# A change to a kernel

A Trainium2 kernel in Tile for eight cores. Each change is traced through the code before it is run; then its result is given, and at the end why.

## The inputs

From the reference program:

~~~python
D_MODEL = 1024
BATCH = 1
SEQ = 1024
DEPTH = 1
CHUNK = 64
N_META = 16
Q_BLOCK = 128
EPS = 1e-6
NEG_INF = -1e30
ROPE_BASE = 10000.0
FOX_HEADS = 8
FOX_HEAD_DIM = D_MODEL // (2 * FOX_HEADS)
FOX_WIDTH = FOX_HEADS * FOX_HEAD_DIM
MLA_HEADS = 8
MLA_NOPE_DIM = 64
MLA_ROPE_DIM = 32
MLA_V_DIM = D_MODEL // (2 * MLA_HEADS)
MLA_Q_RANK = D_MODEL // 4
MLA_KV_RANK = D_MODEL // 8
MLA_QK_DIM = MLA_NOPE_DIM + MLA_ROPE_DIM
MLA_WIDTH = MLA_HEADS * MLA_V_DIM
D_MIX = FOX_WIDTH + MLA_WIDTH
IN_SPLITS = (FOX_WIDTH, FOX_WIDTH, FOX_WIDTH, FOX_HEADS, FOX_WIDTH,
             MLA_Q_RANK, MLA_KV_RANK, MLA_ROPE_DIM, MLA_WIDTH)
D_IN = sum(IN_SPLITS)
kernel_name = "hybrid_fox_mla_parallel_heads"
_drawn_inputs = setup_float32
def setup_float32(seed: int = 0) -> dict:
    key = jax.random.key(0)
    ks = jax.random.split(key, 14)
    n = jax.random.normal
    f32 = jnp.float32
    return {
        "x": n(ks[0], (BATCH, SEQ, D_MODEL), f32),
        "meta": n(ks[1], (N_META, D_MODEL), f32),
        "norm_pre": 1.0 + 0.05 * n(ks[2], (DEPTH, D_MODEL), f32),
        "norm_post": 1.0 + 0.05 * n(ks[3], (DEPTH, D_MODEL), f32),
        "w_in": n(ks[4], (DEPTH, D_MODEL, D_IN), f32) * D_MODEL ** -0.5,
        "b_f": 2.0 + 0.5 * n(ks[5], (DEPTH, FOX_HEADS), f32),
        "q_norm": 1.0 + 0.05 * n(ks[6], (DEPTH, MLA_Q_RANK), f32),
        "w_uq": n(ks[7], (DEPTH, MLA_Q_RANK, MLA_HEADS * MLA_QK_DIM), f32) * MLA_Q_RANK ** -0.5,
        "kv_norm": 1.0 + 0.05 * n(ks[8], (DEPTH, MLA_KV_RANK), f32),
        "w_ukv": n(ks[9], (DEPTH, MLA_KV_RANK, MLA_HEADS * (MLA_NOPE_DIM + MLA_V_DIM)), f32) * MLA_KV_RANK ** -0.5,
        "w_out": n(ks[10], (DEPTH, D_MIX, D_MODEL), f32) * D_MIX ** -0.5,
    }
def setup_float32(seed=0):
    import zlib
    import numpy as np
    out = dict(_drawn_inputs(seed))
    spreads = {}
    factors = {'q_norm': 5.054, 'kv_norm': 3.14}
    for name, (base, spread) in spreads.items():
        noise = np.random.default_rng([zlib.crc32(name.encode()), seed]).standard_normal(out[name].shape)
        drawn = base * np.exp(spread * noise) if base else spread * noise
        out[name] = __import__('jax').numpy.asarray(drawn.astype(out[name].dtype))
    for name, factor in factors.items():
        out[name] = (out[name] * factor).astype(out[name].dtype)
    return out
def setup_inputs():
    return {k: jnp.asarray(v).astype(jnp.bfloat16) for k, v in setup_float32(0).items()}
~~~

## The kernel

This version passes the check below.

~~~python
import numpy as np
import ml_dtypes
from concourse import mybir
import concourse.bass as bass
from concourse.masks import make_identity
BF = mybir.dt.bfloat16
F32 = mybir.dt.float32
A = mybir.AluOpType
AF = mybir.ActivationFunctionType
X = mybir.AxisListType.X
PSUM = bass.MemoryType.PSUM
NEG = -1e30
EPS = 1e-6
def input_shard_spec():
    return {}
def _consts():
    p = np.arange(128)
    bf = ml_dtypes.bfloat16
    triS = np.where(p[None, :] > p[:, None], NEG, 0.0)
    triT = triS.T
    mlaS = np.where((p[None, :] >= 64) & (p[:, None] < 64), NEG, 0.0)
    mlaT = mlaS.T
    upper = (p[:, None] <= p[None, :])
    group = ((p[:, None] % 32) == (p[None, :] % 32))
    metacol = (p < 16)[:, None]
    cb = np.concatenate([triS, triT, mlaS, mlaT, upper, group, metacol], axis=1).astype(bf)
    pos = np.concatenate([np.arange(1024) + 16, np.minimum(p, 15)]).astype(np.float32)
    inv = np.float32(10000.0) ** (-np.arange(0, 32, 2, dtype=np.float32) / np.float32(32))
    ang = pos[:, None] * inv[None, :].astype(np.float32)
    rope = np.concatenate([np.cos(ang), np.sin(ang)], axis=1).astype(np.float32)
    return cb, rope
def kernel(tc, ins, outs):
    nc = tc.nc
    cb_np, rope_np = _consts()
    ALL = [list(range(8))]
    x = ins["x"][0]
    w_in = ins["w_in"][0].rearrange("(k p) c -> p k c", p=128)
    nc.scalar.preload_act_table_set("natural_log_exp_and_others")
    with tc.tile_pool(name="sb", bufs=1) as pool, \
            tc.tile_pool(name="rot", bufs=3) as rot, \
            tc.tile_pool(name="pp", bufs=1, space=PSUM) as pp, \
            tc.manual_schedule():
        def bank(tag, bufs, dt=F32, n=512):
            return pp.tile([128, n], dt, name=tag, tag=tag, bufs=bufs)
        def col(ap, n):
            return ap.rearrange("p (k o) -> p k o", o=1).broadcast_to([128, ap.shape[1], n])
        junkw = pool.tile([128, 512], BF, name="junkw")
        nc.vector.memset(junkw[:].bitcast(F32), 0.0)
        xT = pool.tile([128, 8, 1024], BF, name="xT")
        xTm = pool.tile([128, 8, 128], BF, name="xTm")
        g8 = pool.tile([8, 128], BF, name="g8")
        nc.sync.dma_start(out=g8[:], in_=ins["norm_pre"][0].rearrange("(k p) -> k p", p=128))
        def load_x(t0, t1):
            nc.sync.dma_start_transpose(out=xT[:, :, 128 * t0:128 * t1], in_=x[128 * t0:128 * t1, :])
        load_x(0, 1)
        ident_t = pool.tile([128, 128], BF, name="ident")
        make_identity(nc, ident_t[:])
        ident = ident_t[:]
        apid = nc.scalar.partition_id()
        dpid = nc.vector.partition_id()
        gpid = nc.gpsimd.partition_id()
        wqk_raw = pool.tile([128, 8, 128], BF, name="wqk_raw")
        wn_raw = pool.tile([128, 8, 193], BF, name="wn_raw")
        def load_w(eng, i, dst, off, n=64):
            eng.dma_start(out=dst, in_=w_in[:, :, bass.ds(i * n + off, n)])
        load_w(nc.scalar, apid, wqk_raw[:, :, 0:64], 0)
        load_w(nc.scalar, apid, wqk_raw[:, :, 64:128], 512)
        load_w(nc.scalar, apid, wn_raw[:, :, 0:64], 1024)
        load_x(1, 2)
        pid = nc.sync.partition_id()
        load_x(2, 3)
        load_w(nc.gpsimd, gpid, wn_raw[:, :, 192:193], 1536, 1)
        load_w(nc.gpsimd, gpid, wn_raw[:, :, 64:128], 1544)
        load_w(nc.gpsimd, gpid, wn_raw[:, :, 128:192], 2472)
        nc.vector.memset(xTm[:].bitcast(F32), 0.0)
        nc.sync.dma_start_transpose(out=xTm[:, :, 0:16], in_=ins["meta"][:, :])
        load_x(3, 4)
        load_x(4, 6)
        load_x(6, 8)
        wlat = pool.tile([128, 8, 416], BF, name="wlat")
        nc.sync.dma_start(out=wlat[:], in_=w_in[:, :, 2056:2472])
        cb_d = nc.inline_tensor(cb_np)
        cb = pool.tile([128, 769], BF, name="cb")
        nc.sync.dma_start(out=cb[:], in_=cb_d[:, :])
        triS, triT, mlaS, mlaT = (cb[:, 128 * n:128 * n + 128] for n in range(4))
        bfb = pool.tile([128, 1], BF, name="bfb")
        nc.sync.dma_start(out=bfb[:], in_=ins["b_f"][0:1, bass.ds(pid, 1)].partition_broadcast(128))
        norms = pool.tile([128, 3], BF, name="norms")
        nc.sync.dma_start(out=norms[:, 0:2], in_=ins["q_norm"][0].rearrange("(k p) -> p k", p=128))
        nc.sync.dma_start(out=norms[:, 2:3], in_=ins["kv_norm"][0].rearrange("(k p) -> p k", p=128))
        rope_d = nc.inline_tensor(rope_np)
        rope_own = pool.tile([128, 32], F32, name="rope_own")
        nc.sync.dma_start(out=rope_own[:], in_=rope_d[bass.ds(pid * 128, 128), :])
        rope_meta = pool.tile([128, 32], F32, name="rope_meta")
        nc.sync.dma_start(out=rope_meta[:], in_=rope_d[1024:1152, :])
        wukv = pool.tile([128, 1024], BF, name="wukv")
        nc.sync.dma_start(out=wukv[:], in_=ins["w_ukv"][0])
        wuq = pool.tile([128, 2, 768], BF, name="wuq")
        nc.sync.dma_start(out=wuq[:], in_=ins["w_uq"][0].rearrange("(k p) c -> p k c", p=128))
        wukv_own = pool.tile([128, 128], BF, name="wukv_own")
        nc.sync.dma_start(out=wukv_own[:], in_=ins["w_ukv"][0][:, bass.ds(pid * 128, 128)])
        wout = pool.tile([128, 8, 1024], BF, name="wout")
        gpost = pool.tile([128, 256], BF, name="gpost")
        xres = pool.tile([128, 4, 256], BF, name="xres")
        def late_loads():
            for n in range(2):
                nc.sync.dma_start(out=wout[64 * n:64 * n + 64, :, :],
                                  in_=ins["w_out"][0][512 * n:512 * n + 512, :].rearrange("(r p) c -> p r c", p=64))
            xv = x.rearrange("(q t) d -> t q d", q=4)
            for g in range(4):
                nc.sync.dma_start(out=gpost[32 * g:32 * g + 32, :],
                                  in_=ins["norm_post"][0, 256 * g:256 * g + 256].partition_broadcast(32))
                nc.sync.dma_start(out=xres[32 * g:32 * g + 32, :, :],
                                  in_=xv[bass.ds(pid * 32, 32), :, 256 * g:256 * g + 256])
        eps = pool.tile([128, 1], F32, name="eps")
        nc.vector.memset(eps[:], EPS)
        onec = pool.tile([128, 1], BF, name="onec")
        nc.vector.memset(onec[:], 1.0)
        one32 = pool.tile([128, 1], F32, name="one32")
        nc.vector.memset(one32[:], 1.0)
        ones9 = pool.tile([128, 9], F32, name="ones9")
        nc.vector.memset(ones9[:], 1.0)
        gps0 = pp.tile([128, 8], BF, name="gps0", tag="C", bufs=1)
        nc.tensor.transpose(gps0[:], g8[:], ident_t[0:8, 0:8])
        gpre = pool.tile([128, 8], BF, name="gpre")
        nc.vector.tensor_copy(gpre[:], gps0[:])
        metaG = pool.tile([128, 8, 128], BF, name="metaG")
        pay = pool.tile([128, 8, 322], BF, name="pay")
        qT = pool.tile([128, 1024], BF, name="qT")
        kT = pool.tile([128, 1152], BF, name="kT")
        nc.gpsimd.memset(qT[64:128, :].bitcast(F32), 0.0)
        nc.gpsimd.memset(kT[64:128, :].bitcast(F32), 0.0)
        nc.gpsimd.memset(qT[64:67, :], 1.0)
        nc.gpsimd.memset(kT[96:97, 0:1040], 1.0)
        V = pool.tile([128, 9, 65], BF, name="V")
        nc.gpsimd.memset(V[:, 0:8, 64:65], 1.0)
        ones32 = pool.tile([128, 128], F32, name="ones32")
        nc.gpsimd.memset(ones32[:], 1.0)
        ones32 = ones32[:]
        mcol = {}
        for h in ("fox", "mla"):
            mcol[h] = pool.tile([128, 8, 3], F32, name=f"mcol_{h}")
            nc.gpsimd.memset(mcol[h][:], -3e38)
        kn = pool.tile([128, 8, 97], BF, name="kn")
        nc.gpsimd.memset(kn[:, :, 96:97], 1.0)
        nc.gpsimd.tensor_tensor(metaG[:], xTm[:], col(gpre[:], 128), A.mult)
        nc.gpsimd.memset(pay[:].bitcast(F32), 0.0)
        nc.gpsimd.memset(pay[:, :, 320:321], 1.0)
        upper_t = pool.tile([128, 257], F32, name="upper_t")
        upper, group, mcolmask = upper_t[:, 0:128], upper_t[:, 128:256], upper_t[:, 256:257]
        knm = pool.tile([128, 97], BF, name="knm")
        Vm = pool.tile([128, 65], BF, name="Vm")
        kTm = pool.tile([128, 128], BF, name="kTm")
        nc.gpsimd.memset(kTm[:].bitcast(F32), 0.0)
        norm32 = pool.tile([128, 3], F32, name="norm32")
        bf32 = pool.tile([128, 1], F32, name="bf32")
        def late_setup():
            nc.gpsimd.tensor_copy(upper_t[:], cb[:, 512:769])
            for dst in (V[:, 8, 64:65], knm[:, 96:97], Vm[:, 64:65]):
                nc.gpsimd.tensor_copy(dst, mcolmask)
            nc.gpsimd.tensor_copy(norm32[:], norms[:])
            nc.gpsimd.tensor_copy(bf32[:], bfb[:])
        wn = pool.tile([128, 8, 193], BF, name="wn")
        wqk = pool.tile([128, 8, 128], BF, name="wqk")
        nc.vector.scalar_tensor_tensor(wqk[:, :, 0:64], wqk_raw[:, :, 0:64], 0.125, col(gpre[:], 64), A.mult, A.mult)
        nc.vector.tensor_tensor(wqk[:, :, 64:128], wqk_raw[:, :, 64:128], col(gpre[:], 64), A.mult)
        def fold_wn(c0, c1):
            nc.vector.tensor_tensor(wn[:, :, c0:c1], wn_raw[:, :, c0:c1], col(gpre[:], c1 - c0), A.mult)
        def warm(n, w=512):
            ps = bank("B", 2)
            for _ in range(n):
                nc.tensor.matmul(ps[:, 0:w], lhsT=junkw[:, 0:128], rhs=junkw[:, 0:w], start=True, stop=True)
        r = pool.tile([128, 9], F32, name="r")
        rh = pool.tile([128, 9], BF, name="rh")
        rl = pool.tile([128, 9], BF, name="rl")
        z = pool.tile([128, 9], F32, name="z")
        rbs = pool.tile([128, 1152], F32, name="rbs")
        ssall = bank("O", 2)
        def blk(t):
            return xTm[:] if t == 8 else xT[:, :, 128 * t:128 * t + 128]
        def rstd(dst, src, n):
            nc.scalar.activation(dst, src, AF.Ln, bias=eps[:], scale=1.0 / n)
            nc.scalar.activation(dst, dst, AF.Exp, scale=-0.5)
        sqs, qkb, natb = {}, {}, {}
        def square(t):
            sqs[t] = rot.tile([128, 8, 128], BF, name="sq", tag="sq", bufs=5)
            nc.scalar.activation(sqs[t][:], blk(t), AF.Square)
        def qk_mm(t):
            if t % 2 == 0:
                qkb[t] = bank("A", 3)
            ps, src = qkb[t - t % 2], blk(t)
            for k in range(8):
                nc.tensor.matmul(ps[:, 128 * (t % 2):128 * (t % 2) + 128], lhsT=wqk[:, k, :], rhs=src[:, k, :],
                                 start=(k == 0), stop=(k == 7))
        def ss_mm(t):
            for k in range(8):
                nc.tensor.matmul(ssall[:, t:t + 1], lhsT=sqs[t][:, k, :], rhs=onec[:], start=(k == 0), stop=(k == 7))
        def r_of(t0, n):
            rr = r[:, t0:t0 + n]
            rstd(rr, ssall[:, t0:t0 + n], 1024)
            nc.vector.tensor_copy(rh[:, t0:t0 + n], rr)
            nc.vector.tensor_tensor(rl[:, t0:t0 + n], rr, rh[:, t0:t0 + n], A.subtract)
        def nat_mm(t):
            if t % 2 == 0:
                natb[t] = bank("O", 2) if t == 8 else bank("B", 2)
            ps, src = natb[t - t % 2], blk(t)
            for k in range(8):
                nc.tensor.matmul(ps[:, 193 * (t % 2):193 * (t % 2) + 193], lhsT=src[:, k, :], rhs=wn[:, k, :],
                                 start=(k == 0), stop=(k == 7))
        def rb_mm(t0, n):
            rb = bank("C", 1)
            for u in range(n):
                j = t0 + u
                o = rb[:, 128 * u:128 * u + 128]
                nc.tensor.matmul(o, lhsT=rh[:, j:j + 1].to_broadcast([128, 128]), rhs=ident, start=True, stop=False)
                nc.tensor.matmul(o, lhsT=rl[:, j:j + 1].to_broadcast([128, 128]), rhs=ident, start=False, stop=True)
            nc.scalar.copy(rbs[:, 128 * t0:128 * (t0 + n)], rb[:, 0:128 * n])
        def evac(t0, n):
            c0, w, rr = 128 * t0, 128 * n, r[:, t0:t0 + n]
            src = natb[t0][:, 0:193 * n].rearrange("p (b c) -> p b c", b=n)
            zz = z[:, 0:1] if t0 == 8 else z[:, 1 + t0:1 + t0 + n]
            nc.vector.tensor_tensor(zz, src[:, :, 192], rr, A.mult)
            nc.vector.tensor_tensor(V[:, t0:t0 + n, 0:64], src[:, :, 0:64], col(rr, 64), A.mult)
            if t0 < 8:
                nc.vector.tensor_tensor(gates[t0 // 4][:, t0 % 4:t0 % 4 + n, :], src[:, :, 64:192], col(rr, 128), A.mult)
        def evac_qk(t0, n):
            c0, w = 128 * t0, 128 * n
            if t0 < 8:
                nc.vector.tensor_tensor(qT[0:64, c0:c0 + w], qkb[t0][0:64, 0:w], rbs[0:64, c0:c0 + w], A.mult)
            nc.vector.tensor_tensor(kT[0:64, c0:c0 + w], qkb[t0][64:128, 0:w], rbs[64:128, c0:c0 + w], A.mult)
        gates = [pool.tile([128, 4, 128], F32, name=f"gates{h}") for h in range(2)]
        gE = [pool.tile([128, 4, 128], F32, name=f"gE{h}") for h in range(2)]
        gs = [pool.tile([128, 4, 128], BF, name=f"gs{h}") for h in range(2)]
        def silu_a(h):
            nc.gpsimd.tensor_scalar(gE[h][:], gates[h][:], -1.0, 80.0, A.mult, A.min)
        def silu_b(h):
            nc.scalar.activation(gE[h][:], gE[h][:], AF.Exp)
            nc.scalar.activation(gE[h][:], gE[h][:], AF.Ln, bias=one32[:])
            nc.scalar.activation(gE[h][:], gE[h][:], AF.Exp, scale=-1.0)
            nc.gpsimd.tensor_tensor(gs[h][:], gates[h][:], gE[h][:], A.mult)
        nz = pool.tile([128, 9], F32, name="nz")
        lf = pool.tile([128, 9], F32, name="lf")
        pre = pool.tile([128, 9], F32, name="pre")
        ncum = pool.tile([128, 9], F32, name="ncum")
        n3 = pool.tile([128, 9, 3], BF, name="n3")
        def logf():
            nc.vector.tensor_scalar(z[:], z[:], bf32[:, 0:1], None, A.add)
            nc.vector.scalar_tensor_tensor(nz[:], z[:], -1.0, z[:], A.mult, A.min)
            nc.scalar.activation(nz[:], nz[:], AF.Exp)
            nc.scalar.activation(nz[:], nz[:], AF.Ln, bias=one32[:])
            nc.vector.scalar_tensor_tensor(lf[:], z[:], 0.0, nz[:], A.min, A.subtract)
            nc.vector.tensor_tensor(lf[:, 0:1], lf[:, 0:1], mcolmask, A.mult)
            nc.vector.memset(pre[:, 0:1], 0.0)
            nc.vector.tensor_tensor_scan(pre[:, 1:9], ones9[:, 0:8], lf[:, 0:8], 0.0, A.mult, A.add)
        def cum_mm():
          cps = bank("C", 1)
          nc.tensor.matmul(cps[:, 0:9], lhsT=upper, rhs=lf[:], start=True, stop=False)
          nc.tensor.matmul(cps[:, 0:9], lhsT=ones32, rhs=pre[:], start=False, stop=True)
          nc.vector.tensor_scalar(ncum[:], cps[:, 0:9], -1.0, None, A.mult)
          nc.vector.tensor_tensor(ncum[:, 0:1], ncum[:, 0:1], mcolmask, A.mult)
          for s in range(3):
              nc.vector.tensor_copy(n3[:, :, s], ncum[:])
              if s < 2:
                  nc.vector.tensor_tensor(ncum[:], ncum[:], n3[:, :, s], A.subtract)
        def cum_rows():
            for c in range(3):
                tiles = range(4 * c, min(9, 4 * c + 4))
                cr = bank("B", 2) if c < 2 else bank("C", 1)
                for u, j in enumerate(tiles):
                    src = 0 if j == 8 else j + 1
                    nc.tensor.matmul(cr[0:3, 128 * u:128 * u + 128], lhsT=n3[:, src, :], rhs=ident, start=True, stop=True)
                nn = 128 * len(tiles)
                if c == 0:
                    nc.scalar.copy(kT[64:67, 512 * c:512 * c + nn], cr[0:3, 0:nn])
                else:
                    nc.vector.tensor_copy(kT[64:67, 512 * c:512 * c + nn], cr[0:3, 0:nn])
        ownG = pool.tile([128, 8, 128], BF, name="ownG")
        rown = pool.tile([128, 1], F32, name="rown")
        qn = pool.tile([128, 8, 96], BF, name="qn")
        rp = pool.tile([128, 8, 64], F32, name="rp")
        e = pool.tile([128, 8, 322], BF, name="e")
        ems_t = [pool.tile([128, 8, 32], BF, name=f"em{p}") for p in range(4)]
        ygs_t = [pool.tile([128, 8, 256], BF, name=f"yg{p}") for p in range(4)]
        chan = {}
        def send(dst, src, **kw):
            cc, sems = chan["cc"], chan["sems"]
            sem = sems.pop(0)
            inc = cc.remote_dma_broadcast_einops(dst, src, remote_sem=sem, **kw)
            cc.wait_inc(sem, inc, acquire=[dst])
        def rope(dst, src, tab, nh, scl, eng=None):
            eng = eng or nc.vector
            c = tab[:, 0:16].rearrange("p (o f) -> p o f", o=1).broadcast_to([128, nh, 16])
            s = tab[:, 16:32].rearrange("p (o f) -> p o f", o=1).broadcast_to([128, nh, 16])
            tmp = rot.tile([128, nh, 64], F32, name="rp", tag=f"rp{nh}", bufs=2)
            for o, (xs, t) in enumerate((((0, 16), c), ((16, 32), s), ((0, 16), s), ((16, 32), c))):
                if scl is None:
                    eng.tensor_tensor(tmp[:, :, 16 * o:16 * o + 16], src[:, :, xs[0]:xs[1]], t, A.mult)
                else:
                    eng.scalar_tensor_tensor(tmp[:, :, 16 * o:16 * o + 16], src[:, :, xs[0]:xs[1]], scl, t, A.mult, A.mult)
            eng.tensor_tensor(dst[:, :, 0:16], tmp[:, :, 0:16], tmp[:, :, 16:32], A.subtract)
            eng.tensor_tensor(dst[:, :, 16:32], tmp[:, :, 32:48], tmp[:, :, 48:64], A.add)
        latb = {}
        ro, rm = rown[:], r[:, 8:9]
        cl = pool.tile([128, 416], BF, name="cl")
        clm = pool.tile([128, 160], BF, name="clm")
        junk = pool.tile([128, 256], F32, name="junk")
        s2 = pool.tile([128, 3], F32, name="s2")
        rs2 = pool.tile([128, 3], F32, name="rs2")
        cT = pool.tile([128, 512], BF, name="cT")
        kr1 = pool.tile([128, 1, 32], BF, name="kr1")
        qr = pool.tile([128, 8, 32], F32, name="qr")
        def mla_lat():
            nc.vector.tensor_copy(rown[:], r[:, bass.ds(dpid, 1)])
            lat = bank("A", 3)
            for k in range(8):
                nc.tensor.matmul(lat[:, 0:416], lhsT=ownG[:, k, :], rhs=wlat[:, k, :], start=(k == 0), stop=(k == 7))
            latm = bank("O", 2)
            for k in range(8):
                nc.tensor.matmul(latm[:, 0:160], lhsT=metaG[:, k, :], rhs=wlat[:, k, 256:416], start=(k == 0), stop=(k == 7))
            nc.vector.tensor_scalar(cl[:], lat[:, 0:416], ro, None, A.mult)
            nc.vector.tensor_scalar(clm[:], latm[:, 0:160], rm, None, A.mult)
            nc.scalar.activation(junk[:], cl[:, 0:256], AF.Square, accum_out=s2[:, 0:1])
            nc.scalar.activation(junk[:, 0:128], cl[:, 256:384], AF.Square, accum_out=s2[:, 1:2])
            nc.scalar.activation(junk[:, 0:128], clm[:, 0:128], AF.Square, accum_out=s2[:, 2:3])
            rstd(rs2[:, 0:1], s2[:, 0:1], 256)
            rstd(rs2[:, 1:3], s2[:, 1:3], 128)
        def mla_tp():
            tp = bank("B", 2, BF, 1024)
            for n in range(3):
                nc.tensor.transpose(tp[:, 128 * n:128 * n + 128], cl[:, 128 * n:128 * n + 128], ident)
            nc.tensor.transpose(tp[:, 384:512], clm[:, 0:128], ident)
            nc.vector.tensor_scalar(cT[:, 0:128], tp[:, 0:128], norm32[:, 0:1], None, A.mult)
            nc.vector.tensor_scalar(cT[:, 128:256], tp[:, 128:256], norm32[:, 1:2], None, A.mult)
            nc.vector.tensor_scalar(cT[:, 256:512], tp[:, 256:512], norm32[:, 2:3], None, A.mult)
            rope(kr1[:], cl[:, 384:416].rearrange("p (o f) -> p o f", o=1), rope_own[:], 1, None, nc.gpsimd)
            nc.gpsimd.tensor_copy(kn[:, :, 64:96], kr1[:].broadcast_to([128, 8, 32]))
            rope(knm[:, 64:96].rearrange("p (o f) -> p o f", o=1), clm[:, 128:160].rearrange("p (o f) -> p o f", o=1),
                 rope_meta[:], 1, None, nc.gpsimd)
        def mla_q(n):
            qp = bank("A", 3)
            for k in range(2):
                nc.tensor.matmul(qp[:, 0:384], lhsT=cT[:, 128 * k:128 * k + 128], rhs=wuq[:, k, 384 * n:384 * n + 384],
                                 start=(k == 0), stop=(k == 1))
            v = qp[:, 0:384].rearrange("p (h c) -> p h c", h=4)
            nc.scalar.activation(qr[:, 4 * n:4 * n + 4, :], v[:, :, 64:96], AF.Copy, scale=rs2[:, 0:1])
            nc.scalar.activation(qn[:, 4 * n:4 * n + 4, 0:64], v[:, :, 0:64], AF.Copy, scale=rs2[:, 0:1])
            if n == 1:
                rope(qn[:, :, 64:96], qr[:], rope_own[:], 8, None)
        def mla_kv(n):
            kvp = bank("A", 3)
            nc.tensor.matmul(kvp[:], lhsT=cT[:, 256:384], rhs=wukv[:, 512 * n:512 * n + 512], start=True, stop=True)
            v = kvp[:].rearrange("p (h c) -> p h c", h=4)
            if n == 0:
                nc.scalar.activation(kn[:, 0:4, 0:64], v[:, :, 0:64], AF.Copy, scale=rs2[:, 1:2])
                nc.scalar.activation(pay[:, 0:4, 256:320], v[:, :, 64:128], AF.Copy, scale=rs2[:, 1:2])
            else:
                nc.vector.tensor_scalar(kn[:, 4:8, 0:64], v[:, :, 0:64], rs2[:, 1:2], None, A.mult)
                nc.vector.tensor_scalar(pay[:, 4:8, 256:320], v[:, :, 64:128], rs2[:, 1:2], None, A.mult)
        def mla_kvm():
            kvm = bank("C", 1)
            nc.tensor.matmul(kvm[:, 0:128], lhsT=cT[:, 384:512], rhs=wukv_own[:], start=True, stop=True)
            nc.scalar.activation(knm[:, 0:64], kvm[:, 0:64], AF.Copy, scale=rs2[:, 2:3])
            nc.scalar.activation(Vm[:, 0:64], kvm[:, 64:128], AF.Copy, scale=rs2[:, 2:3])
        def mla_tk():
            tk = bank("B", 2, BF, 1024)
            for hh in range(8):
                nc.tensor.transpose(tk[0:97, 128 * hh:128 * hh + 128], kn[:, hh, :], ident)
            nc.scalar.copy(pay[0:97, :, 128:256], tk[0:97, :].rearrange("p (h c) -> p h c", h=8))
        def mla_tm():
            tm = bank("C", 1, BF, 1024)
            nc.tensor.transpose(tm[0:97, 0:128], knm[:], ident)
            nc.scalar.copy(kTm[0:97, :], tm[0:97, 0:128])
        def mla_tq():
            tq = bank("B", 2, BF, 1024)
            for hh in range(8):
                nc.tensor.transpose(tq[0:96, 128 * hh:128 * hh + 128], qn[:, hh, :], ident)
            nc.vector.tensor_copy(pay[0:96, :, 0:128], tq[0:96, :].rearrange("p (h c) -> p h c", h=8))
        def mla_send():
            send(e[:], pay[:], rearrange="R P S F -> S P R F")
        def q_of(h, i, rows):
            return qT[0:rows, 128 * i:128 * i + 128] if h == "fox" else e[0:rows, i, 0:128]
        def k_of(h, j, rows):
            if h == "fox":
                return kT[0:rows, 128 * j:128 * j + 128]
            return kTm[0:rows, :] if j == 8 else e[0:rows, j, 128:256]
        def v_of(h, j):
            if h == "fox":
                return V[:, j, :]
            return Vm[:] if j == 8 else e[:, j, 256:321]
        def kspan(h, j0, j1, rows):
            if h == "fox":
                return kT[0:rows, 128 * j0:128 * j1].rearrange("p (j c) -> p j c", c=128)
            return e[0:rows, j0:j1, 128:256]
        def max_meta(h):
            ps = bank("B", 2)
            for i in range(8):
                nc.tensor.matmul(ps[:, 16 * i:16 * i + 16], lhsT=q_of(h, i, 128), rhs=k_of(h, 8, 128)[:, 0:16],
                                 start=True, stop=True)
            nc.vector.tensor_reduce(mcol[h][:, :, 2], ps[:, 0:128].rearrange("p (i c) -> p i c", i=8), axis=X, op=A.max)
        def max_block(h, i):
            for c in range(i // 4 + 1):
                j0, j1 = 4 * c, min(i + 1, 4 * c + 4)
                n = 128 * (j1 - j0)
                ps = bank("B", 2)
                last = j1 == i + 1
                nc.tensor.matmul(ps[:, 0:n], lhsT=q_of(h, i, 128), rhs=kspan(h, j0, j1, 128), start=True, stop=not last)
                if last:
                    nc.tensor.matmul(ps[:, n - 128:n], lhsT=ident, rhs=triS if h == "fox" else mlaS, start=False, stop=True)
                nc.vector.tensor_reduce(mcol[h][:, i, c:c + 1], ps[:, 0:n], axis=X, op=A.max)
            if i % 2:
                m1 = rot.tile([128, 2], F32, name="m1", tag="m1")
                nc.vector.tensor_reduce(m1[:], mcol[h][:, i - 1:i + 1, :], axis=X, op=A.max)
                mb = rot.tile([128, 2], BF, name="mb", tag="mb")
                nc.vector.tensor_scalar(mb[:], m1[:], -1.0, None, A.mult)
                mbs[h, i // 2] = mb
        mbs = {}
        def max_rows(h, p):
            mb = mbs[h, p]
            ps = bank("C", 1)
            for u in range(2):
                nc.tensor.matmul(ps[:, 128 * u:128 * u + 128], lhsT=mb[:, u:u + 1].to_broadcast([128, 128]), rhs=ident,
                                 start=True, stop=True)
            if h == "fox":
                nc.scalar.copy(qT[96:97, 256 * p:256 * p + 256], ps[96:97, 0:256])
            else:
                nc.scalar.copy(e[96:97, 2 * p:2 * p + 2, 0:128], ps[96:97, 0:256].rearrange("p (j c) -> p j c", c=128))
        mix = pool.tile([128, 8, 128], BF, name="mix")
        Obank = {}
        finished = set()
        pend = []
        def finish_block(h, i):
            O = Obank.pop((h, i))
            finished.add((h, i))
            rc = rot.tile([128, 1], F32, name="rc", tag="rc")
            nc.vector.reciprocal(rc[:], O[:, 64:65])
            o0 = 0 if h == "fox" else 64
            nc.vector.scalar_tensor_tensor(mix[:, i, o0:o0 + 64], O[:, 0:64], rc[:, 0:1], gs[i // 4][:, i % 4, o0:o0 + 64], A.mult, A.mult)
        def flush():
            P, grp = pend.pop(0)
            for u, (h, i, j) in enumerate(grp):
                if j == 8:
                    Obank[h, i] = bank("O", 2)[:, 0:65]
                nc.tensor.matmul(Obank[h, i], lhsT=P[:, 128 * u:128 * u + 128], rhs=v_of(h, j),
                                 start=(j == 8), stop=(j == i))
                if j == i:
                    finish_block(h, i)
        def soft_group(grp):
            ps = bank("A", 3)
            for u, (h, i, j) in enumerate(grp):
                o = ps[:, 128 * u:128 * u + 128]
                diag = j == i
                nc.tensor.matmul(o, lhsT=k_of(h, j, 128), rhs=q_of(h, i, 128), start=True, stop=not diag)
                if diag:
                    nc.tensor.matmul(o, lhsT=ident, rhs=triT if h == "fox" else mlaT, start=False, stop=True)
            P = rot.tile([128, 512], BF, name="P", tag="P", bufs=4)
            n = 128 * len(grp)
            nc.scalar.activation(P[:, 0:n], ps[:, 0:n], AF.Exp, scale=1.0 if grp[0][0] == "fox" else 96.0 ** -0.5)
            pend.append((P, grp))
            if len(pend) > 2:
                flush()
        def groups(h, i0, i1):
            tiles = [(h, i, j) for i in range(i0, i1) for j in [8] + list(range(i + 1))]
            return [tiles[n:n + 4] for n in range(0, len(tiles), 4)]
        yw = outs[0][0]
        def piece(p):
            tp2 = bank("B", 2, BF, 1024)
            for u in range(2):
                nc.tensor.transpose(tp2[:, 128 * u:128 * u + 128], mix[:, 2 * p + u, :], ident)
            mt = rot.tile([128, 8, 32], BF, name="mt", tag="mt", bufs=4)
            nc.vector.tensor_copy(mt[:].rearrange("p s f -> p (s f)"), tp2[:, 0:256])
            em = ems_t[p]
            send(em[:], mt[:], rearrange="R P S F -> S P R F")
            return em
        def outproj(p, em):
            yp = bank("A", 3)
            for rr_ in range(8):
                for g in range(4):
                    nc.tensor.matmul(yp[32 * g:32 * g + 32, 0:256], lhsT=em[:, rr_, :], rhs=wout[:, rr_, 256 * g:256 * g + 256],
                                     start=(rr_ == 0), stop=(rr_ == 7), tile_position=(0, 32 * g))
            js = rot.tile([128, 256], F32, name="js", tag="js", bufs=2)
            s1 = rot.tile([128, 1], F32, name="s1", tag="s1", bufs=2)
            nc.scalar.activation(js[:], yp[:, 0:256], AF.Square, accum_out=s1[:])
            gps = bank("C", 1)
            nc.tensor.matmul(gps[:, 0:1], lhsT=group, rhs=s1[:], start=True, stop=True)
            r1 = rot.tile([128, 1], F32, name="r1", tag="r1", bufs=2)
            rstd(r1[:], gps[:, 0:1], 1024)
            t1 = rot.tile([128, 256], F32, name="t1", tag="t1", bufs=2)
            nc.vector.scalar_tensor_tensor(t1[:], yp[:, 0:256], r1[:, 0:1], gpost[:], A.mult, A.mult)
            yo = rot.tile([128, 256], BF, name="yo", tag="yo", bufs=4)
            nc.vector.tensor_tensor(yo[:], t1[:], xres[:, p, :], A.add)
            yg = ygs_t[p]
            send(yg[:], yo[:], repeat="R p f -> S p R f")
            for g in range(4):
                dst = yw[256 * p:256 * p + 256, 256 * g:256 * g + 256].rearrange("(r t) f -> t r f", r=8)
                nc.sync.dma_start(out=dst, in_=yg[32 * g:32 * g + 32, :, :])
        warm(8)
        square(0)
        qk_mm(0)
        warm(2)
        square(1)
        qk_mm(1)
        ss_mm(0)
        ss_mm(1)
        fold_wn(0, 64)
        fold_wn(64, 128)
        warm(2)
        square(2)
        r_of(0, 2)
        qk_mm(2)
        fold_wn(128, 193)
        nat_mm(0)
        nat_mm(1)
        rb_mm(0, 2)
        square(3)
        qk_mm(3)
        ss_mm(2)
        square(8)
        evac(0, 2)
        evac_qk(0, 2)
        ss_mm(3)
        r_of(2, 2)
        square(4)
        nat_mm(2)
        nat_mm(3)
        ss_mm(8)
        rb_mm(2, 2)
        square(5)
        r_of(8, 1)
        evac(2, 2)
        evac_qk(2, 2)
        silu_a(0)
        square(6)
        nc.vector.tensor_tensor(ownG[:], xT[:, :, bass.ds(dpid * 128, 128)], col(gpre[:], 128), A.mult)
        square(7)
        nat_mm(8)
        qk_mm(8)
        qk_mm(4)
        qk_mm(5)
        ss_mm(4)
        ss_mm(5)
        rb_mm(8, 1)
        evac(8, 1)
        evac_qk(8, 1)
        ss_mm(6)
        ss_mm(7)
        r_of(4, 4)
        mla_lat()
        nat_mm(4)
        nat_mm(5)
        rb_mm(4, 4)
        late_setup()
        mla_tp()
        silu_b(0)
        evac(4, 2)
        evac_qk(4, 2)
        nat_mm(6)
        nat_mm(7)
        evac(6, 2)
        logf()
        silu_a(1)
        qk_mm(6)
        mla_q(0)
        mla_q(1)
        qk_mm(7)
        evac_qk(6, 2)
        cum_mm()
        mla_kv(0)
        mla_kv(1)
        mla_kvm()
        cum_rows()
        mla_tk()
        mla_tm()
        max_meta("fox")
        max_block("fox", 0)
        max_block("fox", 1)
        outs_all = [e[:]] + [t[:] for t in ems_t] + [t[:] for t in ygs_t]
        with tc.collective(replica_groups=ALL, shared_outs=outs_all, sems=9) as cc:
            chan["cc"], chan["sems"] = cc, list(cc.sems)
            mla_tq()
            mla_send()
            late_loads()
            max_block("fox", 2)
            max_block("fox", 3)
            max_rows("fox", 0)
            silu_b(1)
            ems = {}
            outd = []
            clock = [0]
            when = {}
            def advance():
                clock[0] += 1
                q = len(ems)
                if q < 4 and ("mla", 2 * q + 1) in finished:
                    ems[q] = piece(q)
                    when[q] = clock[0]
                q = len(outd)
                if q in ems and clock[0] - when[q] >= 4:
                    outproj(q, ems[q])
                    outd.append(0)
            todo = []
            for step in range(8):
                h, p = ("fox", "mla")[step // 4], step % 4
                todo += [(h, i, j) for i in (2 * p, 2 * p + 1) for j in [8] + list(range(i + 1))]
                grps = []
                while len(todo) >= 4:
                    grps.append(todo[:4])
                    todo = todo[4:]
                blocks = []
                if step + 2 < 8:
                    h2, p2 = ("fox", "mla")[(step + 2) // 4], (step + 2) % 4
                    blocks = [(h2, 2 * p2), (h2, 2 * p2 + 1)]
                if step == 2:
                    max_meta("mla")
                for n in range(max(len(grps), len(blocks) + 1)):
                    if n < len(grps):
                        soft_group(grps[n])
                    if n == 0 and step + 1 < 8:
                        max_rows(("fox", "mla")[(step + 1) // 4], (step + 1) % 4)
                    if n > 0 and n - 1 < len(blocks):
                        max_block(*blocks[n - 1])
                    advance()
            while pend:
                flush()
            advance()
            while len(outd) < 4:
                outproj(len(outd), ems[len(outd)])
                outd.append(0)
~~~

## The check

Each version is built for the chip and then run in the instruction-level simulator with its race detector on. The run must end, and the outputs must be finite and agree with the reference within bounds. A version can fail by a data race, a semaphore race, a deadlock, NaN or inf, wrong values, a read of memory that it has not written, or a refusal by the build. The simulator fills memory that was never written with NaN and refuses most reads of bytes that still belong to an earlier tile. Tile gives a tile its slot at its first write; tiles of one tag take their slots in the order in which the code first writes them, while other ready work may be reordered; a deadlock over slots is found when the kernel is built.

## Change 1, to the kernel above

~~~diff
--- before.py
+++ after.py
@@ -68,13 +68,13 @@
         load_w(nc.scalar, apid, wn_raw[:, :, 0:64], 1024)
         load_x(1, 2)
         pid = nc.sync.partition_id()
+        load_w(nc.gpsimd, gpid, wn_raw[:, :, 64:65], 1536, 1)
         load_x(2, 3)
-        load_w(nc.gpsimd, gpid, wn_raw[:, :, 192:193], 1536, 1)
-        load_w(nc.gpsimd, gpid, wn_raw[:, :, 64:128], 1544)
-        load_w(nc.gpsimd, gpid, wn_raw[:, :, 128:192], 2472)
+        load_x(3, 4)
+        load_w(nc.sync, pid, wn_raw[:, :, 65:129], 1544)
+        load_w(nc.sync, pid, wn_raw[:, :, 129:193], 2472)
         nc.vector.memset(xTm[:].bitcast(F32), 0.0)
         nc.sync.dma_start_transpose(out=xTm[:, :, 0:16], in_=ins["meta"][:, :])
-        load_x(3, 4)
         load_x(4, 6)
         load_x(6, 8)
         wlat = pool.tile([128, 8, 416], BF, name="wlat")
@@ -154,12 +154,15 @@
         nc.gpsimd.memset(kTm[:].bitcast(F32), 0.0)
         norm32 = pool.tile([128, 3], F32, name="norm32")
         bf32 = pool.tile([128, 1], F32, name="bf32")
+        negm = pool.tile([128, 9], F32, name="negm")
+        nc.gpsimd.memset(negm[:, 1:9], -1.0)
         def late_setup():
             nc.gpsimd.tensor_copy(upper_t[:], cb[:, 512:769])
             for dst in (V[:, 8, 64:65], knm[:, 96:97], Vm[:, 64:65]):
                 nc.gpsimd.tensor_copy(dst, mcolmask)
             nc.gpsimd.tensor_copy(norm32[:], norms[:])
             nc.gpsimd.tensor_copy(bf32[:], bfb[:])
+            nc.gpsimd.tensor_scalar(negm[:, 0:1], mcolmask, -1.0, None, A.mult)
         wn = pool.tile([128, 8, 193], BF, name="wn")
         wqk = pool.tile([128, 8, 128], BF, name="wqk")
         nc.vector.scalar_tensor_tensor(wqk[:, :, 0:64], wqk_raw[:, :, 0:64], 0.125, col(gpre[:], 64), A.mult, A.mult)
@@ -182,9 +185,12 @@
             nc.scalar.activation(dst, src, AF.Ln, bias=eps[:], scale=1.0 / n)
             nc.scalar.activation(dst, dst, AF.Exp, scale=-0.5)
         sqs, qkb, natb = {}, {}, {}
-        def square(t):
-            sqs[t] = rot.tile([128, 8, 128], BF, name="sq", tag="sq", bufs=5)
-            nc.scalar.activation(sqs[t][:], blk(t), AF.Square)
+        def square(t, dve=False):
+            sqs[t] = rot.tile([128, 8, 128], BF, name="sq", tag="sq", bufs=6)
+            if dve:
+                nc.vector.tensor_tensor(sqs[t][:], blk(t), blk(t), A.mult)
+            else:
+                nc.scalar.activation(sqs[t][:], blk(t), AF.Square)
         def qk_mm(t):
             if t % 2 == 0:
                 qkb[t] = bank("A", 3)
@@ -200,13 +206,17 @@
             rstd(rr, ssall[:, t0:t0 + n], 1024)
             nc.vector.tensor_copy(rh[:, t0:t0 + n], rr)
             nc.vector.tensor_tensor(rl[:, t0:t0 + n], rr, rh[:, t0:t0 + n], A.subtract)
-        def nat_mm(t):
-            if t % 2 == 0:
+        def nat_mm(t, c0, c1):
+            if t % 2 == 0 and c0 == 0:
                 natb[t] = bank("O", 2) if t == 8 else bank("B", 2)
-            ps, src = natb[t - t % 2], blk(t)
+            ps, src, o = natb[t - t % 2], blk(t), 193 * (t % 2)
             for k in range(8):
-                nc.tensor.matmul(ps[:, 193 * (t % 2):193 * (t % 2) + 193], lhsT=src[:, k, :], rhs=wn[:, k, :],
+                nc.tensor.matmul(ps[:, o + c0:o + c1], lhsT=src[:, k, :], rhs=wn[:, k, c0:c1],
                                  start=(k == 0), stop=(k == 7))
+        def natv(t):
+            nat_mm(t, 0, 65)
+        def natg(t):
+            nat_mm(t, 65, 193)
         def rb_mm(t0, n):
             rb = bank("C", 1)
             for u in range(n):
@@ -215,14 +225,16 @@
                 nc.tensor.matmul(o, lhsT=rh[:, j:j + 1].to_broadcast([128, 128]), rhs=ident, start=True, stop=False)
                 nc.tensor.matmul(o, lhsT=rl[:, j:j + 1].to_broadcast([128, 128]), rhs=ident, start=False, stop=True)
             nc.scalar.copy(rbs[:, 128 * t0:128 * (t0 + n)], rb[:, 0:128 * n])
-        def evac(t0, n):
-            c0, w, rr = 128 * t0, 128 * n, r[:, t0:t0 + n]
+        def evac_z(t0, n):
             src = natb[t0][:, 0:193 * n].rearrange("p (b c) -> p b c", b=n)
             zz = z[:, 0:1] if t0 == 8 else z[:, 1 + t0:1 + t0 + n]
-            nc.vector.tensor_tensor(zz, src[:, :, 192], rr, A.mult)
+            nc.vector.tensor_tensor(zz, src[:, :, 64], r[:, t0:t0 + n], A.mult)
+        def evac(t0, n):
+            rr = r[:, t0:t0 + n]
+            src = natb[t0][:, 0:193 * n].rearrange("p (b c) -> p b c", b=n)
             nc.vector.tensor_tensor(V[:, t0:t0 + n, 0:64], src[:, :, 0:64], col(rr, 64), A.mult)
             if t0 < 8:
-                nc.vector.tensor_tensor(gates[t0 // 4][:, t0 % 4:t0 % 4 + n, :], src[:, :, 64:192], col(rr, 128), A.mult)
+                nc.vector.tensor_tensor(gates[t0 // 4][:, t0 % 4:t0 % 4 + n, :], src[:, :, 65:193], col(rr, 128), A.mult)
         def evac_qk(t0, n):
             c0, w = 128 * t0, 128 * n
             if t0 < 8:
@@ -256,12 +268,11 @@
           cps = bank("C", 1)
           nc.tensor.matmul(cps[:, 0:9], lhsT=upper, rhs=lf[:], start=True, stop=False)
           nc.tensor.matmul(cps[:, 0:9], lhsT=ones32, rhs=pre[:], start=False, stop=True)
-          nc.vector.tensor_scalar(ncum[:], cps[:, 0:9], -1.0, None, A.mult)
-          nc.vector.tensor_tensor(ncum[:, 0:1], ncum[:, 0:1], mcolmask, A.mult)
-          for s in range(3):
-              nc.vector.tensor_copy(n3[:, :, s], ncum[:])
-              if s < 2:
-                  nc.vector.tensor_tensor(ncum[:], ncum[:], n3[:, :, s], A.subtract)
+          nc.vector.tensor_tensor(n3[:, :, 0], cps[:, 0:9], negm[:], A.mult)
+          nc.vector.tensor_tensor(ncum[:], cps[:, 0:9], negm[:], A.mult)
+          nc.vector.tensor_tensor(n3[:, :, 1], ncum[:], n3[:, :, 0], A.subtract)
+          nc.vector.tensor_tensor(ncum[:], ncum[:], n3[:, :, 0], A.subtract)
+          nc.vector.tensor_tensor(n3[:, :, 2], ncum[:], n3[:, :, 1], A.subtract)
         def cum_rows():
             for c in range(3):
                 tiles = range(4 * c, min(9, 4 * c + 4))
@@ -408,10 +419,8 @@
                     nc.tensor.matmul(ps[:, n - 128:n], lhsT=ident, rhs=triS if h == "fox" else mlaS, start=False, stop=True)
                 nc.vector.tensor_reduce(mcol[h][:, i, c:c + 1], ps[:, 0:n], axis=X, op=A.max)
             if i % 2:
-                m1 = rot.tile([128, 2], F32, name="m1", tag="m1")
-                nc.vector.tensor_reduce(m1[:], mcol[h][:, i - 1:i + 1, :], axis=X, op=A.max)
                 mb = rot.tile([128, 2], BF, name="mb", tag="mb")
-                nc.vector.tensor_scalar(mb[:], m1[:], -1.0, None, A.mult)
+                nc.vector.tensor_reduce(mb[:], mcol[h][:, i - 1:i + 1, :], axis=X, op=A.max, negate=True)
                 mbs[h, i // 2] = mb
         mbs = {}
         def max_rows(h, p):
@@ -471,7 +480,9 @@
             em = ems_t[p]
             send(em[:], mt[:], rearrange="R P S F -> S P R F")
             return em
-        def outproj(p, em):
+        ypb = {}
+        def outproj_a(p):
+            em = ems[p]
             yp = bank("A", 3)
             for rr_ in range(8):
                 for g in range(4):
@@ -480,6 +491,9 @@
             js = rot.tile([128, 256], F32, name="js", tag="js", bufs=2)
             s1 = rot.tile([128, 1], F32, name="s1", tag="s1", bufs=2)
             nc.scalar.activation(js[:], yp[:, 0:256], AF.Square, accum_out=s1[:])
+            ypb[p] = yp, s1
+        def outproj_b(p):
+            yp, s1 = ypb.pop(p)
             gps = bank("C", 1)
             nc.tensor.matmul(gps[:, 0:1], lhsT=group, rhs=s1[:], start=True, stop=True)
             r1 = rot.tile([128, 1], F32, name="r1", tag="r1", bufs=2)
@@ -496,80 +510,92 @@
         warm(8)
         square(0)
         qk_mm(0)
-        warm(2)
+        warm(1)
         square(1)
         qk_mm(1)
+        fold_wn(0, 65)
         ss_mm(0)
         ss_mm(1)
-        fold_wn(0, 64)
-        fold_wn(64, 128)
-        warm(2)
+        natv(0)
+        natv(1)
         square(2)
         r_of(0, 2)
         qk_mm(2)
-        fold_wn(128, 193)
-        nat_mm(0)
-        nat_mm(1)
-        rb_mm(0, 2)
+        natv(2)
         square(3)
         qk_mm(3)
+        natv(3)
+        fold_wn(65, 129)
+        fold_wn(129, 193)
+        square(8, True)
         ss_mm(2)
-        square(8)
+        ss_mm(3)
+        r_of(2, 2)
+        natg(0)
+        natg(1)
+        rb_mm(0, 2)
+        square(4)
+        square(5, True)
+        evac_z(0, 2)
         evac(0, 2)
         evac_qk(0, 2)
-        ss_mm(3)
-        r_of(2, 2)
-        square(4)
-        nat_mm(2)
-        nat_mm(3)
+        natg(2)
+        natg(3)
+        rb_mm(2, 2)
         ss_mm(8)
-        rb_mm(2, 2)
-        square(5)
         r_of(8, 1)
+        qk_mm(8)
+        natv(8)
+        square(6)
+        square(7, True)
+        evac_z(2, 2)
         evac(2, 2)
         evac_qk(2, 2)
         silu_a(0)
-        square(6)
-        nc.vector.tensor_tensor(ownG[:], xT[:, :, bass.ds(dpid * 128, 128)], col(gpre[:], 128), A.mult)
-        square(7)
-        nat_mm(8)
-        qk_mm(8)
         qk_mm(4)
+        natv(4)
         qk_mm(5)
+        natv(5)
         ss_mm(4)
         ss_mm(5)
         rb_mm(8, 1)
+        nc.vector.tensor_tensor(ownG[:], xT[:, :, bass.ds(dpid * 128, 128)], col(gpre[:], 128), A.mult)
+        natv(6)
+        natv(7)
+        ss_mm(6)
+        ss_mm(7)
+        late_setup()
+        r_of(4, 4)
+        evac_z(8, 1)
         evac(8, 1)
         evac_qk(8, 1)
-        ss_mm(6)
-        ss_mm(7)
-        r_of(4, 4)
+        evac_z(4, 2)
+        evac_z(6, 2)
         mla_lat()
-        nat_mm(4)
-        nat_mm(5)
+        logf()
+        natg(4)
+        natg(5)
         rb_mm(4, 4)
-        late_setup()
+        cum_mm()
         mla_tp()
-        silu_b(0)
         evac(4, 2)
         evac_qk(4, 2)
-        nat_mm(6)
-        nat_mm(7)
-        evac(6, 2)
-        logf()
-        silu_a(1)
         qk_mm(6)
+        qk_mm(7)
+        natg(6)
+        natg(7)
         mla_q(0)
         mla_q(1)
-        qk_mm(7)
+        evac(6, 2)
         evac_qk(6, 2)
-        cum_mm()
+        silu_a(1)
         mla_kv(0)
         mla_kv(1)
         mla_kvm()
         cum_rows()
         mla_tk()
         mla_tm()
+        silu_b(0)
         max_meta("fox")
         max_block("fox", 0)
         max_block("fox", 1)
@@ -584,7 +610,7 @@
             max_rows("fox", 0)
             silu_b(1)
             ems = {}
-            outd = []
+            outd, opened = [], {}
             clock = [0]
             when = {}
             def advance():
@@ -593,10 +619,13 @@
                 if q < 4 and ("mla", 2 * q + 1) in finished:
                     ems[q] = piece(q)
                     when[q] = clock[0]
-                q = len(outd)
-                if q in ems and clock[0] - when[q] >= 4:
-                    outproj(q, ems[q])
-                    outd.append(0)
+                for q in range(4):
+                    if q in ems and q not in opened and clock[0] - when[q] >= 3:
+                        outproj_a(q)
+                        opened[q] = clock[0]
+                    elif q in opened and q not in outd and clock[0] - opened[q] >= 3:
+                        outproj_b(q)
+                        outd.append(q)
             todo = []
             for step in range(8):
                 h, p = ("fox", "mla")[step // 4], step % 4
@@ -611,17 +640,26 @@
                     blocks = [(h2, 2 * p2), (h2, 2 * p2 + 1)]
                 if step == 2:
                     max_meta("mla")
-                for n in range(max(len(grps), len(blocks) + 1)):
-                    if n < len(grps):
-                        soft_group(grps[n])
-                    if n == 0 and step + 1 < 8:
-                        max_rows(("fox", "mla")[(step + 1) // 4], (step + 1) % 4)
-                    if n > 0 and n - 1 < len(blocks):
-                        max_block(*blocks[n - 1])
+                rows = [("R", (("fox", "mla")[(step + 1) // 4], (step + 1) % 4))] if step + 1 < 8 else []
+                seq = [("G", g) for g in grps[:1]] + [("M", m) for m in blocks[:1]] + [("G", g) for g in grps[1:2]] + rows
+                seq += [("G", g) for g in grps[2:3]] + [("M", m) for m in blocks[1:]] + [("G", g) for g in grps[3:]]
+                for kind, arg in seq:
+                    if kind == "G":
+                        soft_group(arg)
+                    elif kind == "M":
+                        max_block(*arg)
+                    else:
+                        max_rows(*arg)
                     advance()
             while pend:
                 flush()
             advance()
-            while len(outd) < 4:
-                outproj(len(outd), ems[len(outd)])
-                outd.append(0)
+            for q in range(4):
+                if q not in opened:
+                    outproj_a(q)
+                    if q == 3 and 2 not in outd:
+                        outproj_b(2)
+                        outd.append(2)
+            for q in range(4):
+                if q not in outd:
+                    outproj_b(q)
~~~

### Trace

1. The hunks in order.
   - Loads: the forget column moves to `wn_raw` column 64, on the gpsimd queue. The two gate blocks go to 65:129 and 129:193 on the sync queue, and `load_x(3, 4)` comes earlier.
   - `negm` [128, 9] F32 is new, filled by a memset and in `late_setup`.
   - `square` gains a vector form; tag `sq` goes from 5 to 6 buffers.
   - `nat_mm` takes a column range; `natv` writes columns 0:65 and `natg` writes 65:193 of one tag "B" bank.
   - `evac` is split into `evac_z` and `evac`.
   - `cum_mm` builds `n3` straight from PSUM with `negm`.
   - `max_block` drops `m1` and reduces into bf16 `mb` with `negate=True`.
   - `outproj` is split; its tag "A" bank `yp` and its `s1` stay open between the halves.
   - The prologue is reordered, and so are the main loop and the tail.

2. Does every column of `wn` have a writer before its first read? `fold_wn(0, 65)` precedes `natv(0)`. `fold_wn(65, 129)` and `fold_wn(129, 193)` precede `natg(0)`. The loads cover 0:64, 64:65, 65:129 and 129:193 of `wn_raw`. `pid` is assigned before `load_w(nc.sync, pid, ...)`. `evac_z` reads column 64 and the gates read 65:193, which matches the new layout. Tile 8 gets only `natv(8)`, and `evac(8, 1)` reads only columns 0:64.

3. Does splitting a bank's groups disturb accumulation? The Trainium skill (PSUM) says that a `first_mm` clears bits over the bank and the written quadrants, not data, and harms only a group still open there. `natv(0)` ends with `stop=(k == 7)` before `natv(1)` starts, and `natg(0)` follows both. No two of these groups are interleaved in one bank, so finished sums stay.

4. The `sq` ring: first writes run 0, 1, 2, 3, 8, 4, then 5, 6, 7. Tile 5 needs the slot of tile 0, read by `ss_mm(0)` earlier in the code; tiles 6 and 7 need those of 1 and 2, read by `ss_mm(1)` and `ss_mm(2)`, also earlier. All nine `ss_mm` calls precede the `r_of` calls that read them. Closed.

5. `z` and `negm`. `evac_z` fills z[0], z[1:3], z[3:5], z[5:7] and z[7:9] before `logf()`. `negm[:, 1:9]` is memset and `negm[:, 0:1]` is written in `late_setup()`, which is called before `logf()` and `cum_mm()`. In `cum_mm`, each vector `tensor_tensor` has one PSUM input, `cps`, the other being in SBUF. The three residual terms come out as in the older loop.

6. `mb` is a max into bf16, followed by negation; a max accumulates no sum, and rounding is symmetric in sign. `mcol` is memset before use. No fault shows here.

7. Tag "A" with three buffers: `ssall` and `natb[8]` are in "O". In the prologue, `qkb[0]` and `qkb[2]` are followed by `qkb[8]` as the third tile; `qkb[4]` comes after `evac_qk(0, 2)` and `evac_qk(2, 2)`; `lat` comes after `evac_qk(8, 1)`. Each reuse follows its readers in the code.

8. Tag "A" in the main loop. The mla groups number 1, 2, 3 and 5 over steps 4 to 7, called g0 to g10. Head blocks 1, 3, 5, 7 end in g1, g3, g6, g10, and `flush` lags by two groups. With the clock counted from 1 at g3: `piece(0)` at 1, `piece(1)` and `outproj_a(0)` at 4 (after g5). At 7 (after g8) come `piece(2)`, `outproj_b(0)` and `outproj_a(1)`. At 10 come `piece(3)`, `outproj_b(1)` and `outproj_a(2)`. The tail does `outproj_a(3)`, `outproj_b(2)`, `outproj_b(3)`. At most two `yp` are open, and soft groups g6 to g8 have two other slots while `yp` 0 is held. With slots taken from a free pool this closes. All nine sends take one semaphore each out of `sems=9`.

9. Do `max_rows` calls still find `mbs`? At step s the rows for s+1 use blocks traced at step s-1. They precede the groups of step s+1. At step 2 `max_meta("mla")` precedes the first mla `max_block`. Closed.

10. Tag "B" has two buffers. First writes: `warm(8)`, `warm(1)`, `natb[0]`, `natb[2]`, `natb[4]`, `natb[6]`, then `tp` in `mla_tp`. `natb[0]` and `natb[2]` reuse the warm banks, which nothing reads. `natv(4)` follows `evac(0, 2)`, so `natb[4]` takes the first slot. `natv(6)` follows `evac(2, 2)`, so `natb[6]` takes the second.

11. Which slot does `tp` get? The order is `mla_lat()`, `logf()`, `natg(4)`, `natg(5)`, `rb_mm(4, 4)`, `cum_mm()`, `mla_tp()`, `evac(4, 2)`, `evac_qk(4, 2)`, `qk_mm(6)`, `qk_mm(7)`, `natg(6)`, `natg(7)`, and later `evac(6, 2)`. At `mla_tp()`, `natb[4]` still owes its reads in `evac(4, 2)`, and `natb[6]` owes the writes of `natg(6)` and the reads of `evac(6, 2)`. Only the forget column of each has been read, so both buffers are held.

12. Does the cycle close? The transposes into `tp` on TensorE need `natb[4]` released, hence `evac(4, 2)` on VectorE. Ahead of it in code order on VectorE stand the three `nc.vector.tensor_scalar(cT[...], tp[...], ...)`, which need those transposes. The Trainium skill (PSUM) says the VectorE queue is strict FIFO, so `evac(4, 2)` cannot overtake them once queued. In code order neither can start.

13. Could the scheduler lift `evac(4, 2)` over the `cT` writes? Its data, `natg(4)`, `natg(5)` and `r_of(4, 4)`, are ready, so reordering would break the cycle. The whole body, however, sits under `tc.manual_schedule()`, whose name points to code order; its implementation is not printed. Before the change, `natb[6]` was first written after `mla_tp()` and `evac(4, 2)`, so `tp` always had the second buffer. Moving `natv(6)` ahead removes that spare.

14. Other places in "B" after this: `cum_rows` and `mla_tk` come after `evac(6, 2)` and would fit. For "C" with one buffer, each bank is read before the next is written, including `gps` inside `outproj_b`.

15. Weighing: values, addresses and semaphores trace clean. The one fault is the third live tile of a two-buffer tag at `mla_tp()`. If code order is kept, the wait cycle is certain and the build should find it; it disappears only if the manual schedule still lets ready vector work pass. The forecast is a deadlock over the slots of "B".

Verdict before the run: it deadlocks (chance of passing: 21 in 100).

### Result

The version deadlocked.

~~~text
concourse.bass_interp.DeadlockException: Deadlock detected!
Tile B_649 (needed by I-650, InstMatmult from kernel.py::341) is waiting for a slot of tag 'B' (without tag= or offset=, a tile's tag is its name) of pool 'pp' (bufs=2); all of that tag's slots are held by B_484, B_530.
If the tiles on a line above must be live at the same time, raise bufs= for their tag or give some of them another tag.
Core 0, ins I-651, InstMatmult from kernel.py::341 deadlocked waiting for instruction I-650, InstMatmult from kernel.py::341 to start in instruction I-651
Core 0, ins I-652, InstMatmult from kernel.py::341 deadlocked waiting for instruction I-651, InstMatmult from kernel.py::341 to start in instruction I-652
Core 0, ins I-653, InstMatmult from kernel.py::342 deadlocked waiting for instruction I-652, InstMatmult from kernel.py::341 to start in instruction I-653
Core 0, ins I-653, InstMatmult from kernel.py::342 deadlocked waiting for instruction I-650, InstMatmult from kernel.py::341 to start in instruction I-653
Core 0, ins I-654, InstTensorScalarPtr from kernel.py::343 deadlocked waiting for instruction I-650, InstMatmult from kernel.py::341 to complete in instruction I-654
Core 0, ins I-654, InstTensorScalarPtr from kernel.py::343 deadlocked waiting for instruction I-652, InstMatmult from kernel.py::341 to complete in instruction I-654
Core 0, ins I-654, InstTensorScalarPtr from kernel.py::343 deadlocked waiting for instruction I-653, InstMatmult from /opt
~~~

## Trying a fix

Steps 11 and 12 found it: B_649 is `tp`, likely held off by `natb[4]` and `natb[6]` as B_484 and B_530; I-650 is its first transpose, I-654 the first `cT` write. A repair must place `evac(4, 2)` before `mla_tp()`, which keeps the early forget columns.

~~~diff
--- before.py
+++ after.py
@@ -578,6 +578,6 @@
         rb_mm(4, 4)
         cum_mm()
+        evac(4, 2)
         mla_tp()
-        evac(4, 2)
         evac_qk(4, 2)
         qk_mm(6)
~~~

`evac(4, 2)` needs only `natg(4)`, `natg(5)` and `r_of(4, 4)`, all earlier, so `natb[4]` frees its slot for `tp` while `natb[6]` stays held. `cum_rows` follows both the `cT` writes and `evac(6, 2)`. Tags "A", "C" and "O" keep their order and close on recount. The remaining risk is a fault the deadlock hid, such as `negate=True` into bf16 or the split output projection; neither shows one on paper. Chance of passing: 86 in 100.

The patched version passed the check.

The run confirms the order cure and the reading of B_484 and B_530 as `natb[4]` and `natb[6]`: three tiles need not be live in "B". The patched version was not run on a chip. The patch cures the fault; the transposes and `cT` writes now wait for `evac(4, 2)`. "A repair must place `evac(4, 2)` before `mla_tp()`" is too strong: delaying `natv(6)` and `natv(7)`, with the `evac_z(6, 2)`, `logf()` and `cum_mm()` that depend on them, past `mla_tp()` and `evac(4, 2)` would also do, losing early forget columns. "needs only `natg(4)`, `natg(5)` and `r_of(4, 4)`" is false: it also needs `natv(4)` and `natv(5)`, both earlier.

## Why change 1 failed

The rule, at most `bufs=2` live tiles in tag "B", comes from the code and the message. A tile keeps its slot until its last use, and a third tile's first write waits for one of those last uses; if code order is kept, the wait never ends when that last use stands behind the third tile's own instructions on its engine. The original kernel was protected because `nat_mm(6)` came after `mla_tp()` and `evac(4, 2)`: at the first write of `tp`, `natb[2]` had been read out and its slot was free.

On a chip. The build stops while the instructions are being ordered, so no program exists and nothing reaches a chip.

The trace in hindsight. The forecast of a deadlock was right. Steps 10 to 12 decided it and hold, and the patched version bears them out.

Step 1 is false in one detail: "of one tag "B" bank" does not hold for tile 8, whose `natb[8]` is `bank("O", 2)`; step 7 gives it correctly.

Step 5 is also false in one detail: in `cum_mm` only the first two of the five vector `tensor_tensor` calls read `cps` from PSUM, and the other three read `ncum` and `n3`, both in SBUF. No call has two PSUM inputs, so its conclusion stands.

Step 13 rested on the unprinted implementation of `tc.manual_schedule()`. The result settles its doubt: `evac(4, 2)` was not lifted over the `cT` writes.

Recounting the mla groups (1, 2, 3, 5) and the advance clock in step 8 gives the same values.

To carry over. When a first write to a rotating tag is moved earlier, or a tile's last use is moved later, count that tag's live tiles at every first write in between. Where all slots are held, check that the last use which frees one does not itself wait for the new tile. A partial read such as `evac_z` does not release a slot while another use of the tile follows.
